# A change to a kernel

A Trainium2 kernel in Tile. Each change is traced through the code before it is run; then its result is given, and at the end why.

## The inputs

From the reference program:

~~~python
D_MODEL = 1024
BATCH = 1
SEQ = 1024
DEPTH = 2
DEC_BATCH = 1
DEC_SEQ = 64
PAST_LEN = 128
CHUNK = 64
N_META = 16
N_MIXERS = 2
N_GDN_LAYERS = (DEPTH + 1) // 2
N_RWKV_LAYERS = DEPTH // 2
EPS = 1e-6
D_FF = -(-8 * D_MODEL // (3 * 256)) * 256
GDN_HEADS = 8
GDN_DK = 128
GDN_DV = 128
GDN_KDIM = GDN_HEADS * GDN_DK
GDN_VDIM = GDN_HEADS * GDN_DV
GDN_QKV = 2 * GDN_KDIM + GDN_VDIM
GDN_IN = GDN_QKV + GDN_VDIM + 2 * GDN_HEADS
CONV_W = 4
RWKV_N = 64
RWKV_HEADS = D_MODEL // RWKV_N
D_DECAY_LORA = max(32, int(round(1.8 * D_MODEL ** 0.5 / 32)) * 32)
D_AAA_LORA = max(32, int(round(1.8 * D_MODEL ** 0.5 / 32)) * 32)
D_GATE_LORA = max(32, int(round(0.6 * D_MODEL ** 0.8 / 32)) * 32)
N_MU = 6
GN_EPS = 64e-5
kernel_name = 'hybrid_gdn_rwkv7_stream_step'
_first_inputs = setup_inputs
_narrow_inputs = setup_inputs
~~~

The reference program's inputs, by name, type and shape:

~~~text
x_prompt: float32 [1, 1024, 1024]
x_sample: float32 [1, 64, 1024]
cache_gdn_conv: float32 [1, 1, 3, 3072]
state_gdn: float32 [1, 1, 8, 128, 128]
cache_rwkv_shift: float32 [1, 1, 1, 1024]
state_rwkv: float32 [1, 1, 16, 64, 64]
meta_tokens: float32 [16, 1024]
norm_mix: float32 [2, 1024]
norm_ffn: float32 [2, 1024]
norm_final: float32 [1024]
gdn_w_in: float32 [1, 1024, 4112]
gdn_conv_w: float32 [1, 4, 3072]
gdn_a_log: float32 [1, 8]
gdn_dt_bias: float32 [1, 8]
gdn_o_norm: float32 [1, 128]
gdn_w_out: float32 [1, 1024, 1024]
rwkv_mu: float32 [1, 6, 1024]
rwkv_w0: float32 [1, 1024]
rwkv_w1: float32 [1, 1024, 64]
rwkv_w2: float32 [1, 64, 1024]
rwkv_a0: float32 [1, 1024]
rwkv_a1: float32 [1, 1024, 64]
rwkv_a2: float32 [1, 64, 1024]
rwkv_g1: float32 [1, 1024, 160]
rwkv_g2: float32 [1, 160, 1024]
rwkv_k_k: float32 [1, 1024]
rwkv_k_a: float32 [1, 1024]
rwkv_r_k: float32 [1, 16, 64]
rwkv_w_r: float32 [1, 1024, 1024]
rwkv_w_k: float32 [1, 1024, 1024]
rwkv_w_v: float32 [1, 1024, 1024]
rwkv_w_o: float32 [1, 1024, 1024]
rwkv_ln_w: float32 [1, 1024]
rwkv_ln_b: float32 [1, 1024]
ffn_w_gate: float32 [2, 1024, 2816]
ffn_w_up: float32 [2, 1024, 2816]
ffn_w_down: float32 [2, 2816, 1024]
~~~

## The kernel

This version passes the check below. Parts that the changes do not touch are left out, as marked.

~~~python
import math
from contextlib import ExitStack
import concourse.bass as bass
import concourse.tile as tile
from concourse import mybir
from concourse.masks import make_identity
from concourse._compat import with_exitstack
F32 = mybir.dt.float32
F32R = mybir.dt.float32r
AF = mybir.ActivationFunctionType
ALU = mybir.AluOpType
PSUM = bass.MemoryType.PSUM
DRAM = bass.MemoryType.DRAM
P = 128
D = 1024
KT = 8
T = 1104
LEAD = 16
SEQ = 1024
DEC = 64
SPL = LEAD + SEQ
FF = 2816
EPS = 1e-6
FULL = [(0, 336), (336, 384), (720, 384)]
LIVE = [(16, 320), (336, 384), (720, 384)]
L1, L2, L3, MV = 4, 3, 5, 2
KB, NI, IV, RE = 12, 4, 92, 20
CH, BU, TA = 28, 24, 16
@with_exitstack
def tile_trunk(ctx, tc, *aps, stages=("gdn", "ffn0", "rwkv", "ffn1"), dbg=None):
# ... lines 31 to 35 left out
    def uid(s):
        _n[0] += 1
        return f"{s}{_n[0]}"
    cp = ctx.enter_context(tc.tile_pool(name="cp", bufs=1))
    wp = None
    def set_wp(es, raw, wb):
        nonlocal wp
        wp = es.enter_context(tc.tile_pool(name=uid("wp"), bufs=wb, reuse_waits="tile"))
        rawb[0] = raw
# ... lines 45 to 47 left out
    def set_ps(es, **bufs):
        nonlocal pp, pb
        pb = bufs
        pp = es.enter_context(tc.tile_pool(name=uid("pp"), bufs=1, space=PSUM, reuse_waits="tile"))
    def psA():
        return pp.tile([P, 512], F32, tag="A", bufs=pb["A"], name=uid("psA"))
    def psB():
        return pp.tile([P, 512], F32, tag="B", bufs=pb["B"], name=uid("psB"))
    def psC():
        return pp.tile([P, 512], F32, tag="C", bufs=pb["C"], name=uid("psC"))
    ident = cp.tile([P, P], F32, name="ident")
    make_identity(nc, ident)
    ones_d = cp.tile([P, P], F32, name="ones_d")
    nc.vector.memset(ones_d, 1.0 / D)
    eps_t = cp.tile([P, 1], F32, name="eps_t")
    nc.vector.memset(eps_t, EPS)
    eps6 = eps_t
    qb_t = cp.tile([P, 1], F32, name="qb_t")
    nc.vector.memset(qb_t, -0.5 * math.log(128.0))
    ones_1 = cp.tile([P, P], F32, name="ones_1")
    nc.vector.memset(ones_1, 1.0)
    ones_v = cp.tile([P, P], F32, name="ones_v")
    nc.vector.memset(ones_v, 1.0 / 128)
    def lnexp_tables():
        nc_pre = tc.keep_in_program_order(nc.scalar.preload_act_table_set("natural_log_exp_and_others"))
        return tc.issue_after(nc_pre.ins)
    def pool(es, name, bufs=1, **kw):
        return es.enter_context(tc.tile_pool(name=uid(name), bufs=bufs, reuse_waits="tile", **kw))
    def split(h, l, src):
        nc.scalar.copy(h, src)
        nc.vector.tensor_tensor(l, src, h.bitcast(F32), ALU.subtract)
    def wunit(src):
        a = src.shape[1] if len(src.shape) == 3 else 1
        raw = wp.tile([P, D], F32, tag="raw", bufs=rawb[0], name=uid("raw"))
        dst = raw.rearrange("p (a b) -> p a b", a=a) if a > 1 else raw
        nc.sync.dma_start(dst, src)
        h = wp.tile([P, KT, P], F32R, tag="wh", name=uid("wh"))
        l = wp.tile([P, KT, P], F32R, tag="wl", name=uid("wl"))
        split(h.rearrange("p a b -> p (a b)"), l.rearrange("p a b -> p (a b)"), raw)
        return h, l
    def colunit(w, c0):
        return wunit(w[:, c0:c0 + P].rearrange("(k p) c -> p k c", p=P))
    def mm3(ps, w, x, ks, n, first=True, last=True):
        for k in ks:
            a = first and k == ks[0]
            z = last and k == ks[-1]
            nc.tensor.matmul(ps, w[0][:, k, :], x[0][:, k, :n], start=a, stop=False)
            nc.tensor.matmul(ps, w[0][:, k, :], x[1][:, k, :n], start=False, stop=False)
            nc.tensor.matmul(ps, w[1][:, k, :], x[0][:, k, :n], start=False, stop=z)
    par = cp.tile([P, 40], F32, name="par")
    with ExitStack() as es:
        set_ps(es, C=1)
        pst = pool(es, "pst")
        st = pst.tile([40, P], F32, name="st")
# ... lines 102 to 104 left out
        ps = psC()
# ... lines 106 to 110 left out
    def load_x(xT, done=()):
        with ExitStack() as es:
            xi = pool(es, "xi", 4)
            for i in range(9):
                t = xi.tile([P, D], F32, tag="xi", name=uid("xi"))
# ... lines 116 to 139 left out
    def rms(tp, xs, n):
        ps = psC()
        for q in range(2):
            sq = tp.tile([P, 4, 384], F32, tag="sq", bufs=2, name=uid("sq"))
            nc.scalar.activation(sq[:, :, :n], xs[:, 4 * q:4 * q + 4], AF.Square)
            for j in range(4):
                nc.tensor.matmul(ps[:, :n], ones_d, sq[:, j, :n], start=q + j == 0, stop=q * j == 3)
        r = tp.tile([P, 384], F32, tag="rs", bufs=2, name=uid("rs"))
        nc.scalar.activation(r[:, :n], ps[:, :n], AF.Ln, bias=eps_t)
        nc.scalar.activation(r[:, :n], r[:, :n], AF.Exp, scale=-0.5)
        return r
    def norm_split(tp, hp, xT, gam, c0, n):
        xs = xT[:, :, c0:c0 + n]
        r = rms(tp, xs, n)
        h = hp.tile([P, KT, n], F32R, tag=f"hnh{c0}", bufs=1, name=uid("hnh"))
        l = hp.tile([P, KT, n], F32R, tag=f"hnl{c0}", bufs=1, name=uid("hnl"))
        for q in range(4):
            y = tp.tile([P, 2, 384], F32, tag="hy", bufs=2, name=uid("hy"))
            for j in range(2):
                k = 2 * q + j
                nc.vector.scalar_tensor_tensor(y[:, j, :n], xs[:, k], gam[:, k:k + 1], r[:, :n], ALU.mult, ALU.mult)
            split(h[:, 2 * q:2 * q + 2, :n], l[:, 2 * q:2 * q + 2, :n], y[:, :, :n])
        return h, l
    def ffn(layer, xT, pieces, fin=None):
        wg, wu, wd = ins["ffn_w_gate"][layer], ins["ffn_w_up"][layer], ins["ffn_w_down"][layer]
        with ExitStack() as es:
# ... lines 166 to 170 left out
            for grp in range(11):
                hid = []
                for gi, (c0, n) in enumerate(pieces):
                    hid.append((tp.tile([P, 2, 384], F32R, tag="hh", bufs=4, name=uid("hh")),
                                tp.tile([P, 2, 384], F32R, tag="hl", bufs=4, name=uid("hl"))))
                for f in range(2):
# ... lines 177 to 182 left out
                    for gi, (c0, n) in enumerate(pieces):
# ... lines 184 to 186 left out
                        s = tp.tile([P, 384], F32, tag="sg", bufs=2, name=uid("sg"))
# ... lines 188 to 205 left out
    def final(tp, xT, gi):
# ... lines 207 to 212 left out
        while t0 < n:
# ... lines 214 to 217 left out
            blocks.append((t0, c, w, tp.tile([P, D], F32, tag="fo", bufs=4, name=uid("fo"))))
            t0 += w
        for q in range(2):
            yt = tp.tile([P, 4, 384], F32, tag="sq", bufs=2, name=uid("fy"))
# ... lines 222 to 229 left out
        for t0, c, w, o in blocks:
            dst = y_prompt[0, c - LEAD:c - LEAD + w] if c < SPL else y_sample[0, c - SPL:c - SPL + w]
            nc.sync.dma_start(dst, o[:w])
    def weaveg(*gens):
        st = [[0, n, q] for n, q in gens]
        while st:
            s = min(st, key=lambda e: e[0] / e[1])
            s[0] += 1
            try:
                next(s[2])
                yield
            except StopIteration:
                st.remove(s)
    def weave(*gens):
        for _ in weaveg(*gens):
            pass
    def upto(n, q):
        for _ in range(n):
            if next(q, 0) is not None:
                return
            yield
    def then(*gens):
        for q in gens:
            yield from q
    def base_inverse(tp, d, beta, res):
        a = tp.tile([P, 32, 32], F32, tag="b32a", bufs=1, name=uid("b32a"))
# ... lines 256 to 258 left out
        t = tp.tile([P, 32, 32], F32, tag="b32t", bufs=1, name=uid("b32t"))
        nc.gpsimd.memset(t, 0.0)
        nc.gpsimd.memset(t.rearrange("p i k -> p (i k)")[:, ::33], 1.0)
        for j in range(31):
            m = 31 - j
            u = tp.tile([P, 256], F32, tag="b32u", bufs=1, name=uid("b32u"))
# ... lines 265 to 270 left out
        tt = tp.tile([P, 32, 32], F32, tag="b32b", bufs=1, name=uid("b32tt"))
        nc.vector.transpose(tt.rearrange("p n i -> p i n"), t)
        tn = tp.tile([P, 32, 32], F32, tag="b32a", bufs=1, name=uid("b32tn"))
# ... lines 274 to 276 left out
    def gdn(hn, dr):
        w_in = ins["gdn_w_in"][0]
        with ExitStack() as es:
            gc = pool(es, "gc")
            cw = gc.tile([P, 97], F32, name="cw")
            cc = gc.tile([P, 3, 24], F32, name="cc")
            ob = gc.tile([P, 2, 72], F32, name="ob")
            qc = gc.tile([P, 9, 4, 8], F32, name="qc")
            egl = gc.tile([P, 8, 10], F32, name="egl")
            mk = gc.tile([P, 2, P], F32, name="mk")
# ... lines 287 to 291 left out
            dps = [gc.tile([P, 32, 32], F32, name=f"dp{i}") for i in range(1)]
            pre0 = [gc.tile([P, 387], F32, name=f"pre0{i}") for i in range(2)]
            for i in range(2):
                nc.gpsimd.memset(pre0[i][:, 0:51], 0.0)
            bcs = [gc.tile([P, 32], F32, name=f"bc{i}") for i in range(2)]
# ... lines 297 to 299 left out
            tfp = [gc.tile([P, 9, P], F32, name=f"tfp{i}") for i in range(2)]
            for i in range(2):
                nc.gpsimd.memset(tfp[i], 0.0)
            t64 = gc.tile([64, 8, 64], F32, name="t64")
            nc.gpsimd.memset(t64[0:32, :, 32:64], 0.0)
            sz0 = gc.tile([P, 384], F32, name="sz0")
            nc.gpsimd.memset(sz0[:, 0:48], 0.0)
            with ExitStack() as es2:
                gs = pool(es2, "gs")
                st = gs.tile([97, P], F32, name="gst")
# ... lines 310 to 314 left out
                st2 = gs.tile([72, P], F32, name="gst2")
# ... lines 316 to 319 left out
                raw = wp.tile([P, D], F32, tag="raw", bufs=rawb[0], name=uid("raw"))
# ... lines 321 to 324 left out
                wh = wp.tile([P, KT, P], F32R, tag="wh", name=uid("wh"))
                wl = wp.tile([P, KT, P], F32R, tag="wl", name=uid("wl"))
                split(wh.rearrange("p a b -> p (a b)"), wl.rearrange("p a b -> p (a b)"), raw)
                ga = gs.tile([8, T], F32, name="ga")
                gb = gs.tile([8, T], F32, name="gb")
# ... lines 330 to 334 left out
                dt = gs.tile([8, 2], F32, name="dt")
                nc.sync.dma_start(dt[:, 0:1], ins["gdn_dt_bias"].rearrange("o h -> h o"))
                nc.sync.dma_start(dt[:, 1:2], ins["gdn_a_log"].rearrange("o h -> h o"))
                nea = gs.tile([8, 1], F32, name="nea")
                nc.scalar.activation(nea, dt[:, 1:2], AF.Exp)
                nc.vector.tensor_scalar_mul(nea, nea, -1.0)
                qr = gs.tile([P, 1152], F32, name="qr")
                nc.gpsimd.memset(qr, 0.0)
                gg = gs.tile([8, 1152], F32, name="gg")
                nc.gpsimd.memset(gg[:, 0:48], 0.0)
                sp = gs.tile([8, T], F32, name="sp")
# ... lines 346 to 351 left out
                msk = gs.tile([8, 1152], F32, name="msk")
# ... lines 353 to 355 left out
                G = qr[0:8]
                nc.vector.tensor_tensor_scan(G, msk, gg, 0.0, ALU.mult, ALU.add)
                nc.sync.dma_start(dr["G"], G)
                bt = gs.tile([8, 1152], F32, name="bt")
# ... lines 360 to 364 left out
                eg = gs.tile([8, 1152], F32, name="eg")
# ... lines 366 to 384 left out
            def proj(c):
                u = colunit(w_in, c)
                for g, (c0, n) in enumerate(FULL):
                    ps = psA()
                    mm3(ps[:, :n], u, hn[g], range(KT), n)
                    yield g, n, ps
            def sigm(dst, src):
                nc.scalar.activation(dst, src, AF.Exp, scale=-1.0)
                nc.scalar.activation(dst, dst, AF.Ln, bias=1.0)
                nc.scalar.activation(dst, dst, AF.Exp, scale=-1.0)
            def conv_silu(s, h):
                f = s * 8 + h
                prev = None
                for g, n, ps in proj(f * P):
                    if g == 0:
                        pre = pre0[f % 2]
                        nc.scalar.copy(pre[:, 51:387], ps[:, :336])
                        L = 384
                    else:
                        pre = tp.tile([P, 390], F32, tag="pre", bufs=2, name=uid("pre"))
                        nc.gpsimd.tensor_copy(pre[:, 0:3], prev[:, 384:387])
                        if g == 1:
                            nc.scalar.copy(pre[:, 3:387], ps[:, :384])
                            L = 384
                        else:
# ... lines 410 to 412 left out
                            L = 387
# ... lines 414 to 417 left out
                    acc = tp.tile([P, 390], F32, tag="acc", name=uid("acc"))
# ... lines 419 to 422 left out
                    sg = tp.tile([P, 390], F32, tag="sg", name=uid("sg"))
                    sigm(sg[:, :L], acc[:, :L])
                    sil = tp.tile([P, 384], F32, tag=f"sil{s}", bufs=1, name=uid("sil"))
# ... lines 426 to 431 left out
            def l2n(sil, dst, bias):
                sq = tp.tile([P, 384], F32, tag="sq", name=uid("sq"))
                nc.scalar.activation(sq, sil, AF.Square)
                ps = psC()
                nc.tensor.matmul(ps[:, :384], ones_1, sq, start=True, stop=True)
                rn = tp.tile([P, 384], F32, tag="rn", name=uid("rn"))
                nc.scalar.activation(rn, ps[:, :384], AF.Ln, bias=eps_t)
                nc.scalar.activation(rn, rn, AF.Exp, scale=-0.5, bias=bias)
                nc.vector.tensor_tensor(dst, sil.rearrange("p (w c) -> p w c", c=P),
                                        rn.rearrange("p (w c) -> p w c", c=P), ALU.mult)
            def dv(k, g, h):
                return dr[k][3 * g:3 * g + 3, :, h].rearrange("w p c -> p w c")
            def tokmaj(src3, col, dst):
                ps = psB()
                v = ps.rearrange("p (a b) -> p a b", a=4)
                for j in range(3):
                    nc.tensor.transpose(v[:, j], src3[j], ident)
                o = tp.tile([P, 3, P], F32, tag="tk", bufs=2, name=uid("tk"))
                nc.vector.tensor_tensor(o, v[:, 0:3], col.unsqueeze(2).to_broadcast([P, 3, P]), ALU.mult)
                nc.sync.dma_start(dst, o)
            for hp in range(4):
                ats = []
                dp, bc = dps[0], bcs[hp % 2]
                for hh in range(2):
                    h = 2 * hp + hh
                    kq = [tp.tile([P, 3, 2, P], F32, tag="kq", bufs=3, name=uid("kq")) for _ in range(3)]
                    at = tp.tile([P, 9, P], F32, tag="at", bufs=3, name=uid("at"))
# ... lines 459 to 464 left out
                    for g, sil in conv_silu(0, h):
                        l2n(sil, kq[g][:, :, 1], qb_t)
                        gbc = tp.tile([P, 3, P], F32, tag="gbc", name=uid("gbc"))
                        nc.sync.dma_start(gbc, dr["G"][h:h + 1, g * 384:(g + 1) * 384].to_broadcast([P, 384])
                                          .rearrange("p (w c) -> p w c", c=P))
                        eu = tp.tile([P, 3, P], F32, tag="eu", name=uid("eu"))
                        qg = tp.tile([P, 3, P], F32, tag="qg", name=uid("qg"))
# ... lines 472 to 481 left out
                        ex = tp.tile([P, 3, P], F32, tag="eu", name=uid("eu"))
# ... lines 483 to 487 left out
                        qk = tp.tile([P, 3, P], F32, tag="qk", name=uid("qk"))
# ... lines 489 to 501 left out
                def late(hp):
                    for h in (2 * hp, 2 * hp + 1):
# ... lines 504 to 507 left out
                        for g, n, ps in proj(3072 + h * P):
                            sg = tp.tile([P, 390], F32, tag="sg", name=uid("sg"))
                            sigm(sg[:, :n], ps[:, :n])
                            sz = sz0 if g == 0 else tp.tile([P, 384], F32, tag="sz", bufs=2, name=uid("sz"))
# ... lines 512 to 514 left out
                def inv(hp, ats, dp, bc):
                    bT = tp.tile([P, 32], F32, tag="bT", bufs=1, name=uid("bT"))
# ... lines 517 to 520 left out
                    for hh in range(2):
# ... lines 522 to 539 left out
                        v1 = tp.tile([P, 9, 32], F32, tag="v1", bufs=1, name=uid("v1"))
# ... lines 541 to 560 left out
                        v2 = tp.tile([P, 8, 64], F32, tag="v2", bufs=1, name=uid("v2"))
# ... lines 562 to 571 left out
            for i, dst in enumerate((p_conv, s_conv)):
                ps = psB()
                nc.tensor.transpose(ps[:72, :P], ob[:, i], ident)
                o = tp.tile([72, P], F32, tag="sq", name=uid("oc"))
# ... lines 576 to 580 left out
    def gdn_chain(dr, dx, xT):
# ... lines 582 to 584 left out
        with ExitStack() as es:
            tp = pool(es, "gch", 2)
            ss = tp.tile([P, 8, P], F32, tag="ss", bufs=1, name="gss")
            nc.sync.dma_start(ss, ins["state_gdn"][0, 0].rearrange("h k v -> k h v"))
            S_ = [None, None]
            for g, (c0, n) in enumerate(FULL):
                yh = tp.tile([P, KT, 384], F32R, tag="yh", name=uid("gyh"))
                yl = tp.tile([P, KT, 384], F32R, tag="yl", name=uid("gyl"))
                for w in range(3 * g, 3 * g + 3):
                    t = {}
                    for k in ("VB", "TT", "KN", "KD", "QK", "QG", "SZ"):
                        if w == 0 and k in ("KN", "QG"):
                            continue
                        t[k] = tp.tile([P, 8, P], F32, tag="l" + k, name=uid(k))
                        nc.sync.dma_start(t[k], dr[k][w])
                    for hf in range(2):
                        hs = range(4 * hf, 4 * hf + 4)
                        hsl = slice(4 * hf, 4 * hf + 4)
                        S = S_[hf]
                        if w == 0:
                            pw = t["VB"][:, hsl]
                        else:
# ... lines 607 to 614 left out
                            pw = tp.tile([P, 4, P], F32, tag="pw", name=uid("pw"))
# ... lines 616 to 622 left out
                        vn = tp.tile([P, 4, P], F32, tag="vn", name=uid("vn"))
                        nc.scalar.copy(vn, pv)
                        if w < 8:
# ... lines 626 to 629 left out
                            s2 = tp.tile([P, 4, P], F32, tag=f"S{hf}", name=uid("S"))
# ... lines 631 to 637 left out
                        else:
                            for i, dst in enumerate((p_gst, s_gst)):
# ... lines 640 to 644 left out
                                s2 = tp.tile([P, 4, P], F32, tag=f"S{hf}", name=uid("S"))
# ... lines 646 to 658 left out
                        sq = tp.tile([P, 512], F32, tag="sq", name=uid("sq"))
# ... lines 660 to 662 left out
                        r = tp.tile([P, 512], F32, tag="rn", name=uid("rn"))
# ... lines 664 to 672 left out
    def oproj(w, hl, xT, c0, n):
        for m in range(KT):
            u = colunit(w, m * P)
            ps = psC()
            mm3(ps[:, :n], u, hl, range(KT), n)
            nc.vector.tensor_tensor(xT[:, m, c0:c0 + n], xT[:, m, c0:c0 + n], ps[:, :n], ALU.add)
    def outproj(w, dy, xT, pieces):
        with ExitStack() as es:
            tp = pool(es, "op", 2)
            for g, (c0, n) in enumerate(pieces):
                y = tp.tile([P, KT, 384], F32, tag="oy", bufs=1, name=uid("oy"))
                nc.sync.dma_start(y[:, :, :n], dy[:, :, g * 384 + 384 - n:(g + 1) * 384].rearrange("f p c -> p f c"))
                h = tp.tile([P, KT, 384], F32R, tag="oh", name=uid("oh"))
                l = tp.tile([P, KT, 384], F32R, tag="ol", name=uid("ol"))
                for q in range(4):
                    split(h[:, 2 * q:2 * q + 2, :n], l[:, 2 * q:2 * q + 2, :n], y[:, 2 * q:2 * q + 2, :n])
                oproj(w, (h, l), xT, c0, n)
    def rwkv_consts(rc):
        c = {}
        st = rc.tile([112, P], F32, name="rst")
# ... lines 693 to 708 left out
        prm = rc.tile([P, 112], F32, name="prm")
        ps = psB()
# ... lines 711 to 713 left out
    def rwkv(hnp, xs_, dx, dr, rc, col, prm, pc):
        dr["A"] = dp_.tile([8, P, 1152], F32, name="rA")
        dr["TT"] = dp_.tile([6, P, 24, 64], F32, name="rTT")
        dr["PQ"] = dp_.tile([8, P, 1152], F32, name="rPQ")
        dr["SW"] = dp_.tile([8, P, 18, 65], F32, name="rSW")
        plb = rc.tile([P, 8, 18], F32, name="plb")
# ... lines 720 to 725 left out
            def pre(g):
                c0, n = FULL[g]
                nc.sync.dma_start(dx[:, :, c0:c0 + n], xT[:, :, c0:c0 + n])
                with lnexp_tables():
                    xs = xT[:, :, c0:c0 + n]
                    r = rms(np_, xs, n)
                    for k in range(KT):
                        nc.vector.scalar_tensor_tensor(xs[:, k], xs[:, k], g_mix[1][:, k:k + 1], r[:, :n], ALU.mult, ALU.mult)
                if g == 2:
                    es2.close()
# ... lines 736 to 741 left out
    def inverses(ip, dr, ids):
        HR = (slice(0, 64), slice(64, 128))
        ttf = ip.tile([P, 24, 64], F32, tag="ttfo", bufs=1, name=uid("ttfo"))
        nc.gpsimd.memset(ttf, 0.0)
        dp = ip.tile([P, 32, 32], F32, tag="rdp", bufs=1, name=uid("rdp"))
        nc.gpsimd.memset(dp[:, 24:32], 0.0)
        def rtmp(tag, bufs=2):
            return ip.tile([P, 384], F32, tag=tag, bufs=bufs, name=uid(tag))
        aos = [None] * 6
        def grams(i):
            ao = aos[i] = ip.tile([P, 24, 32], F32, tag="ao", name=uid("ao"))
# ... lines 753 to 770 left out
        def inverse(i):
            ao = aos[i]
            a = ip.tile([P, 32, 32], F32, tag="b32a", bufs=1, name=uid("b32a"))
            nc.vector.transpose(a.rearrange("p i j -> p (i j)"), dp.rearrange("p n i -> p i n"))
            t = ip.tile([P, 32, 32], F32, tag="b32t", bufs=1, name=uid("b32t"))
            nc.gpsimd.memset(t, 0.0)
            nc.gpsimd.memset(t.rearrange("p i k -> p (i k)")[:, ::33], 1.0)
            for j in range(31):
                m = 31 - j
                w = ip.tile([P, 256], F32, tag="b32u", bufs=1, name=uid("b32u"))
# ... lines 781 to 786 left out
            tt = ip.tile([P, 32, 32], F32, tag="b32b", bufs=1, name=uid("b32tt"))
            nc.vector.transpose(tt.rearrange("p n i -> p i n"), t)
            tn = ip.tile([P, 32, 32], F32, tag="b32a", bufs=1, name=uid("b32tn"))
# ... lines 790 to 795 left out
            for nb in range(2):
# ... lines 797 to 802 left out
                v1 = ip.tile([P, 12, 32], F32, tag="v1", bufs=1, name=uid("v1"))
# ... lines 804 to 827 left out
    def rwkv_a(hnp, col, prm, pc, plb, dr, pre):
        C = math.exp(-0.5)
        with ExitStack() as es:
            rp = pool(es, "ra0")
            omu = rp.tile([P, 48], F32, name="omu")
            o = pc["rwkv_mu"]
            nc.vector.tensor_scalar(omu, prm[:, o:o + 48], -1.0, 1.0, ALU.mult, ALU.add)
            ka1 = rp.tile([P, 8], F32, name="ka1")
            o = pc["rwkv_k_a"]
            nc.vector.tensor_scalar(ka1, prm[:, o:o + 8], -1.0, 1.0, ALU.mult, ALU.add)
            bd1 = rp.tile([P, P], F32, name="bd1")
# ... lines 839 to 841 left out
            ev0 = [rp.tile([P, 384], F32, name=f"ev0{i}") for i in range(2)]
# ... lines 843 to 846 left out
            def mix(s, g, tg, k0=0, nk=KT):
                tp, tag, w = tg
                c0, n = FULL[g]
                h = tp.tile([P, nk, w or n], F32R, tag=tag + "h", bufs=KT // nk, name=uid("mxh"))
                l = tp.tile([P, nk, w or n], F32R, tag=tag + "l", bufs=KT // nk, name=uid("mxl"))
# ... lines 852 to 854 left out
                for k in range(k0, k0 + nk):
                    d = mp.tile([P, 384], F32, tag="md", name=uid("md"))
# ... lines 857 to 868 left out
            def store(ps, n, g, f, name, func=AF.Copy, bias=0.0):
# ... lines 870 to 879 left out
                else:
# ... lines 881 to 883 left out
                    else:
                        e = mp.tile([P, 384], F32, tag="ev", name=uid("ev"))
# ... lines 886 to 892 left out
            def dense(s, w, post, pre=None):
                m = [None] * 3
                def prep(g):
                    m[g] = mix(s, g, (mp, f"mx{g}", 0))
                for fs in [(0, 1, 2), (3,), (4,), (5,), (6, 7)]:
                    us = [colunit(w, f * P) for f in fs]
                    if fs[0] == 0:
                        if pre:
                            pre(0)
                        prep(0)
                        if pre:
                            pre(1)
                    for g in range(3):
                        n = FULL[g][1]
                        for f, u in zip(fs, us):
                            ps = psA()
                            mm3(ps[:, :n], u, m[g], range(KT), n)
                            post(ps, n, g, f)
                            if f == 0 and g < 2:
                                prep(g + 1)
                                if pre and g == 0:
                                    pre(2)
                            yield
            def lora(lp, tags, s, w1, w2, name, func, func2, bias):
                hid = []
                R = w1.shape[1]
                w1v = w1.rearrange("(k p) c -> p k c", p=P)
                def rep(src, nrep):
                    raw = wp.tile([P, D], F32, tag="raw", bufs=rawb[0], name=uid("raw"))
                    m = src.shape[2]
                    for i in range(nrep):
                        nc.sync.dma_start(raw.rearrange("p (k c) -> p k c", k=KT)[:, :, i * m:(i + 1) * m], src)
                    h = wp.tile([P, KT, P], F32R, tag="wh", name=uid("wh"))
                    l = wp.tile([P, KT, P], F32R, tag="wl", name=uid("wl"))
                    split(h.rearrange("p a b -> p (a b)"), l.rearrange("p a b -> p (a b)"), raw)
                    return h, l
                def rep2(src, nrep):
                    raw = wp.tile([P, D], F32, tag="raw", bufs=rawb[0], name=uid("raw"))
                    m = src.shape[0]
                    for i in range(nrep):
                        nc.sync.dma_start(raw[i * m:(i + 1) * m], src)
                    return raw
                def stage1():
                    us = [rep(w1v, 2)] if R == 64 else [rep(w1v[:, :, 0:128], 1), rep(w1v[:, :, 128:160], 4)]
                    for t in tags:
                        hid.append(lp.tile([P, T], F32R, tag=t, bufs=1, name=uid("hid")))
                    for g, (c0, n) in enumerate(FULL):
# ... lines 940 to 948 left out
                        for ui, ps in enumerate(pss):
                            t = lp.tile([P, 384], F32, tag="lt", bufs=1, name=uid("lt"))
# ... lines 951 to 966 left out
                def stage2():
                    if R == 64:
                        raw = rep2(w2, 2)
                        h = wp.tile([P, KT, P], F32R, tag="wh", name=uid("wh"))
                        l = wp.tile([P, KT, P], F32R, tag="wl", name=uid("wl"))
                        split(h.rearrange("p a b -> p (a b)"), l.rearrange("p a b -> p (a b)"), raw)
                        terms = [(h, hid[0]), (l, hid[0])]
                    else:
                        h, l = wunit(w2[0:128])
                        raw = rep2(w2[128:160], 4)
                        h2 = wp.tile([P, KT, P], F32R, tag="wh", name=uid("wh"))
# ... lines 978 to 992 left out
            with ExitStack() as es2:
                lp = pool(es2, "rl", 2)
                sv0 = [lp.tile([P, 6, 65], F32, tag=f"sv0{i}", bufs=1, name=f"sv0{i}") for i in range(2)]
                sv1 = [lp.tile([P, 6, 65], F32, tag=f"sv1{i}", bufs=1, name=f"sv1{i}") for i in range(2)]
# ... lines 997 to 1011 left out
            sm = tp.tile([P, 6, 65], F32, tag="sm", bufs=1, name="sm")
            nc.gpsimd.memset(sm, 1.0)
            nc.gpsimd.memset(sm[:, :, 0:1], 0.0)
            kk0 = [tp.tile([P, 384], F32, tag=f"kk0{i}", bufs=1, name=f"kk0{i}") for i in range(2)]
            k20 = [tp.tile([P, 384], F32, tag=f"k20{i}", bufs=1, name=f"k20{i}") for i in range(2)]
            for t in kk0 + k20:
                nc.gpsimd.memset(t[:, 0:48], 0.0)
            def tmp(tag, shape=None):
                return tp.tile(shape or [P, 384], F32, tag=tag, name=uid(tag))
            def load(tag, k, f, g):
                t = tmp(tag)
                nc.sync.dma_start(t, dr[k][f, :, g * 384:(g + 1) * 384])
                return t
            def c3(t):
                return t.rearrange("p (c t) -> p c t", t=64)
            def post_k(ps, n, g, f):
                o = 384 - n
                A = load("l0", "A", f, g)
# ... lines 1030 to 1043 left out
                nc.vector.tensor_tensor_scan(sw, sm.rearrange("p a b -> p (a b)"), sw, 0.0, ALU.mult, ALU.add)
                pe, pi, pq = tmp("pe"), tmp("pi"), tmp("pq")
                nc.scalar.activation(c3(pe), l[:, :, 0:64], AF.Exp, scale=-C)
                nc.scalar.activation(c3(pi), l[:, :, 1:65], AF.Exp, scale=C)
                nc.scalar.activation(c3(pq), l[:, :, 1:65], AF.Exp, scale=-C)
                nc.gpsimd.tensor_copy(plb[:, f, 6 * g:6 * g + 6], c3(pq)[:, :, 63])
                cs = slice(g * 384, (g + 1) * 384)
                nc.sync.dma_start(dr["PQ"][f, :, cs], pq)
                nc.vector.tensor_tensor(pe, kk, pe, ALU.mult)
                nc.sync.dma_start(dr["KR"][0, f, :, cs], pe)
                bh, kh = tmp("bh"), tmp("kh")
                nc.vector.tensor_tensor(bh, A, pi, ALU.mult)
                nc.sync.dma_start(dr["BK"][0, f, :, cs], bh)
                nc.vector.tensor_tensor(kh, k2, pi, ALU.mult)
                nc.sync.dma_start(dr["BK"][1, f, :, cs], kh)
            for i, (dst, c) in enumerate(((p_shift, SPL), (s_shift, T))):
                t8 = tp.tile([P, 8], F32, tag="t8", bufs=1, name=f"t8{i}")
                nc.vector.tensor_copy(t8, hnp[:, :, c])
                ps = psC()
                nc.tensor.transpose(ps[:8, :P], t8, ident)
                o8 = tp.tile([8, P], F32, tag="o8", bufs=1, name=f"o8{i}")
# ... lines 1065 to 1071 left out
            rt0 = ip.tile([P, 384], F32, tag="rt0", bufs=1, name="rt0")
            nc.gpsimd.memset(rt0[:, 0:48], 0.0)
            def rtmp(tag, bufs=2):
                return ip.tile([P, 384], F32, tag=tag, bufs=bufs, name=uid(tag))
            def post_r(ps, n, g, f):
                o = 384 - n
                cs = slice(g * 384, (g + 1) * 384)
                pq, kh, V = rtmp("pq"), rtmp("kh"), rtmp("l0")
                nc.sync.dma_start(pq, dr["PQ"][f, :, cs])
                nc.sync.dma_start(kh, dr["BK"][1, f, :, cs])
                nc.sync.dma_start(V, dr["V"][f, :, cs])
                rt = rt0 if g == 0 else rtmp("kk")
                nc.vector.tensor_tensor(rt[:, o:], ps[:, :n], pq[:, o:], ALU.mult)
                nc.sync.dma_start(dr["KR"][1, f, :, cs], rt)
                rb = rtmp("k2", 1)
                nc.vector.scalar_tensor_tensor(rb, rt, col("rwkv_r_k", f), kh, ALU.mult, ALU.mult)
                pn = psC()
                nc.tensor.matmul(pn[:, :384], bd1, rb, start=True, stop=True)
                bv = rtmp("bv", 1)
                nc.vector.tensor_tensor(bv, pn[:, :384], V, ALU.mult)
                nc.sync.dma_start(dr["BV"][f, :, cs], bv)
            with lnexp_tables():
                weave((24, dense(0, ins["rwkv_w_r"][0], post_r)), (IV, inverses(ip, dr, range(NI))))
    def rwkv_b(col, plb, dr):
        HR = (slice(0, 64), slice(64, 128))
        w_o = ins["rwkv_w_o"][0]
        with ExitStack() as es:
            set_wp(es, 2, 1)
            tp = pool(es, "rb", 2)
            def one(shape, name):
                return tp.tile(shape, F32, tag=name, bufs=1, name=name)
            bd64, cen = one([P, P], "bd64"), one([P, P], "cen")
            nc.gpsimd.memset(bd64, 0.0)
            nc.gpsimd.memset(bd64[0:64, 0:64], 1.0 / 64)
            nc.gpsimd.memset(bd64[64:128, 64:128], 1.0 / 64)
            nc.vector.tensor_tensor(cen, ident, bd64, ALU.subtract)
            mk = one([P, 2, 64], "rmk")
            nc.gpsimd.memset(mk, 1.0)
            for r in HR:
# ... lines 1111 to 1113 left out
            mkb = mk.unsqueeze(1).to_broadcast([P, 3, 2, 64])
            gne = one([P, 1], "gne")
            nc.vector.memset(gne, 64e-5)
            Sk = [one([P, 4, 64], f"Sk{i}") for i in range(2)]
            for i in range(2):
                nc.gpsimd.memset(Sk[i], 0.0)
            ss = one([P, 8, 64], "ss")
            sst = tp.tile([P, 8, 64], F32, tag="kb", bufs=KB, name="sst")
            nc.sync.dma_start(sst, ins["state_rwkv"][0, 0].rearrange("(f q) i j -> (q i) f j", q=2))
# ... lines 1123 to 1127 left out
            def build(g, hf, half, B):
                cs = slice(g * 384 + 192 * half, g * 384 + 192 * half + 192)
                if half == 0:
                    B["t"] = tp.tile([P, 24, 64], F32, tag="ttf", name=uid("ttf"))
                    nc.sync.dma_start(B["t"], dr["TT"][2 * g + hf])
                W = B["W"][half] = tp.tile([P, 2, 3, 4, 64], F32, tag="W", bufs=KB // 4, name=uid("W"))
                for ff in range(4):
                    f = 4 * hf + ff
                    kb = tp.tile([P, 2, 2, 192], F32, tag="kb", bufs=KB, name=uid("kb"))
                    mb = tp.tile([P, 3, 64], F32, tag="mb", bufs=KB, name=uid("mb"))
                    bt = tp.tile([P, 3, 128], F32, tag="bt", bufs=KB, name=uid("bt"))
                    B["u"][half].append((kb, mb, bt))
                    bk = tp.tile([P, 3, 2, 64], F32, tag="bk", bufs=3, name=uid("bk"))
                    V = tp.tile([P, 192], F32, tag="V", bufs=2, name=uid("V"))
                    for q, r in enumerate(HR):
                        for a in range(2):
                            nc.sync.dma_start(bk[r, :, a ^ q], dr["BK"][a, f, r, cs].rearrange("p (c t) -> p c t", t=64))
                    for q, r in enumerate(HR):
                        nc.sync.dma_start(kb[r, q], dr["KR"][:, f, r, cs].rearrange("a p c -> p a c"))
                    nc.sync.dma_start(V, dr["V"][f, :, cs])
                    pt = [psB(), psB()]
                    pg = [p[:, :384].rearrange("p (c a t) -> p c a t", a=2, t=64) for p in pt]
                    for i in range(3):
                        c = slice(64 * i, 64 * i + 64)
                        for q, r in enumerate(HR):
                            nc.tensor.matmul(pg[q][r, i, 1], bk[r, i, q], kb[r, q, 1, c], start=True, stop=True)
                        for q, r in enumerate(HR):
                            nc.tensor.matmul(pg[q][HR[1 - q], i], bk[r, i, 1 - q], kb[r, q, :, c], start=True, stop=True)
                    for q, r in enumerate(HR):
                        o = HR[1 - q]
                        nc.vector.tensor_tensor(mb[r], pg[q][r, :, 1], mk[r, 1:2].to_broadcast([64, 3, 64]), ALU.mult)
                        nc.vector.tensor_tensor(kb[o, q].rearrange("p a (c t) -> p c a t", t=64), pg[q][o], mkb[o], ALU.mult)
                    yield
                    pt = psB()
                    v = pt[:, :384].rearrange("p (c n) -> p c n", n=128)
                    for i in range(3):
                        for a in range(2):
                            nc.tensor.matmul(v[HR[a], i], bk[:, i, a], ident, start=True, stop=True)
                    nc.scalar.copy(bt, v)
                    yield
                    ps = psB()
                    for i in range(3):
                        c = slice(64 * i, 64 * i + 64)
                        for q, r in enumerate(HR):
                            nc.tensor.matmul(ps[HR[1 - q], c], V[:, c], ident[:, r], start=True, stop=True)
                    for q in range(2):
                        o = HR[1 - q]
                        nc.scalar.copy(W[o, q, :, ff], ps[o, :192].rearrange("p (c t) -> p c t", t=64))
                    yield
            def put_state(S, hf, dst):
                ps = psA()
                for ff in range(4):
                    for r in HR:
                        nc.tensor.matmul(ps[r, ff * 64:ff * 64 + 64], S[r, ff], ident[r, r], start=True, stop=True)
                so = tp.tile([P, 4, 64], F32, tag="so", bufs=1, name=uid("so"))
                nc.scalar.copy(so.rearrange("p f v -> p (f v)"), ps[:, :256])
                nc.sync.dma_start(dst[0, 0, 8 * hf:8 * hf + 8].rearrange("(f q) i j -> (q i) f j", q=2), so)
            def psv():
                return psA()[:, :256].rearrange("p (f v) -> p f v", v=64)
            def chain(i, g, hf, B, half):
                ysb = B["y"][half] = tp.tile([P, 4, 3, 64], F32, tag="ysb", bufs=3, name=uid("ysb"))
                ttf = B["t"]
                W = B["W"][half]
# ... lines 1191 to 1194 left out
                for cc in range(3):
                    c = 3 * half + cc
                    t = slice(64 * cc, 64 * cc + 64)
                    if g == 2 and c == 5:
                        for q, r in enumerate(HR):
                            nc.vector.tensor_copy(W[r, q, cc], ss[r, 4 * hf:4 * hf + 4])
# ... lines 1201 to 1204 left out
                    pm = tp.tile([P, 4, 64], F32, tag="pm", name=uid("pm"))
                    nc.scalar.copy(pm, pv)
                    pl = plb[:, 4 * hf:4 * hf + 4, 6 * g + c:6 * g + c + 1].to_broadcast([P, 4, 64])
                    sd = tp.tile([P, 4, 64], F32, tag="sd", name=uid("sd"))
# ... lines 1209 to 1226 left out
                    tmp = tp.tile([P, 4, 64], F32, tag="st", name=uid("st"))
# ... lines 1228 to 1242 left out
            def tail(g, hf, B):
                yy = [tp.tile([P, 4, 384], F32R, tag=t, bufs=1, name=uid(t)) for t in ("yh", "yl")]
                n = LIVE[g][1]
                o = 384 - n
                cs = slice(g * 384 + o, (g + 1) * 384)
                for ff in range(4):
                    f = 4 * hf + ff
                    bv = tp.tile([P, 384], F32, tag="lbv", bufs=2, name=uid("lbv"))
                    nc.sync.dma_start(bv[:, :n], dr["BV"][f, :, cs])
                    gt = tp.tile([P, 384], F32, tag="lgt", bufs=2, name=uid("lgt"))
                    nc.sync.dma_start(gt[:, :n], dr["GT"][f, :, cs])
                    pc_ = psC()
                    m = 192 - o
                    for a, b, h in ((0, m, 0), (m, n, 1)):
                        nc.tensor.matmul(pc_[:, a:b], cen, B["y"][h][:, ff].rearrange("p c t -> p (c t)")[:, 192 - (b - a):],
                                         start=True, stop=True)
                    rs = tp.tile([P, 384], F32, tag="gsq", bufs=1, name=uid("gsq"))
                    nc.scalar.activation(rs[:, :n], pc_[:, :n], AF.Square)
                    yield
                    ps = psC()
                    nc.tensor.matmul(ps[:, :n], bd64, rs[:, :n], start=True, stop=True)
                    rs = rs[:, :n]
                    nc.scalar.activation(rs, ps[:, :n], AF.Ln, bias=gne)
                    nc.scalar.activation(rs, rs, AF.Exp, scale=-0.5)
                    nc.vector.scalar_tensor_tensor(rs, pc_[:, :n], col("rwkv_ln_w", f), rs, ALU.mult, ALU.mult)
                    nc.vector.scalar_tensor_tensor(rs, rs, col("rwkv_ln_b", f), bv[:, :n], ALU.add, ALU.add)
                    nc.vector.tensor_tensor(rs, rs, gt[:, :n], ALU.mult)
                    split(yy[0][:, ff, :n], yy[1][:, ff, :n], rs)
                    yield
                c0 = LIVE[g][0]
                for mp in range(4):
                    u = wunit(w_o[512 * hf:512 * hf + 512, 256 * mp:256 * mp + 256].rearrange("(k p) c -> p k c", p=P))
                    wv = [t.rearrange("p (k m) c -> p k m c", m=2) for t in u]
                    for mm in range(2):
                        m = 2 * mp + mm
                        xt = tp.tile([P, 384], F32, tag="xt", bufs=4, name=uid("xt"))
                        nc.sync.dma_start(xt[:, :n], dr["X"][:, m, c0:c0 + n])
                        ps = psC()
                        mm3(ps[:, :n], (wv[0][:, :, mm], wv[1][:, :, mm]), yy, range(4), n)
                        nc.vector.tensor_tensor(xt[:, :n], xt[:, :n], ps[:, :n], ALU.add)
                        nc.sync.dma_start(dr["X"][:, m, c0:c0 + n], xt[:, :n])
                        yield
            def batch():
                return {"W": [None, None], "u": [[], []], "y": [None, None]}
            seq = [(g, hf) for g in range(3) for hf in range(2)]
            Bs = [batch() for _ in seq]
            def build2(i):
                return then(build(*seq[i], 0, Bs[i]), build(*seq[i], 1, Bs[i]))
            weave((1, build2(0)))
            rest = inverses(tp, dr, range(NI, 6)) if NI < 6 else None
            done = None
            for i, (g, hf) in enumerate(seq):
                gens = [(CH, then(chain(i, g, hf, Bs[i], 0), chain(i, g, hf, Bs[i], 1)))]
                if i < 5:
                    gens.append((BU, build2(i + 1)))
                if done:
                    gens.append((TA, done))
                if rest and i < NI - 1:
                    gens.append((RE, upto(RE, rest)))
                weave(*gens)
                done = tail(g, hf, Bs[i])
            for _ in done:
                pass
    gkeep = cp.tile([P, 81], F32, name="gkeep")
    dqc = cp.tile([P, 9, 8], F32, name="dqc")
    dp_ = ctx.enter_context(tc.tile_pool(name="dp", bufs=1, space=DRAM))
    dx = dp_.tile([P, KT, T], F32, name="dx")
    if "gdn" in stages:
        dr = {k: dp_.tile([9, P, 8, P], F32, name="d" + k) for k in ("KN", "VB", "KD", "QG", "TT", "QK", "SZ")}
        dr["G"] = dp_.tile([8, 1152], F32, name="dG")
        with ExitStack() as es:
# ... lines 1314 to 1316 left out
            with ExitStack() as es2:
                xp0 = pool(es2, "xp0")
                np_ = pool(es2, "nt", 2)
                xT = xp0.tile([P, KT, T], F32, name="xT0")
# ... lines 1321 to 1327 left out
    with ExitStack() as es:
        set_ps(es, B=1)
        col, prm, pc = rwkv_consts(rc)
    xs_ = ExitStack()
    xp = pool(xs_, "xp")
    xfull = xp.tile([P, KT, T + 1], F32, name="xT")
# ... lines 1334 to 1354 left out
    if "rwkv" in stages:
        rs_ = {k: dp_.tile([8, P, 1152], F32, name="r" + k) for k in ("V", "GT", "BV")}
        for k in ("KR", "BK"):
            rs_[k] = dp_.tile([2, 8, P, 1152], F32, name="r" + k)
# ... lines 1359 to 1364 left out
    with ExitStack() as es:
# ... lines 1366 to 1368 left out
        xT = xq.tile([P, KT, T], F32, name="xT2")
# ... lines 1370 to 1381 left out
_INS = ['x_prompt', 'x_sample', 'cache_gdn_conv', 'state_gdn', 'cache_rwkv_shift', 'state_rwkv', 'meta_tokens',
# ... lines 1383 to 1386 left out
_OUTS = [((1, 1024, 1024), 'float32'), ((1, 64, 1024), 'float32'), ((1, 1, 3, 3072), 'float32'),
# ... lines 1388 to 1390 left out
def kernel(**inputs):
# ... lines 1392 to 1398 left out
    for name in _INS:
        a = _np.ascontiguousarray(inputs[name])
        arrays[f"in_{name}_dram"] = a
        args.append(nc.dram_tensor(f"in_{name}_dram", a.shape, _mybir.dt.from_np(a.dtype), kind="ExternalInput").ap())
    for i, (shape, dtype) in enumerate(_OUTS):
        dt = _mybir.dt.from_np(_np.dtype(dtype))
        args.append(nc.dram_tensor(f"out_{i}_dram", shape, dt, kind="ExternalOutput").ap())
# ... lines 1406 to 1410 left out
~~~

## The check

Each version is built for the chip and then run in the instruction-level simulator with its race detector on. The run must end, and the outputs must be finite and agree with the reference within bounds. A version can fail by a data race, a semaphore race, a deadlock, NaN or inf, wrong values, a read of memory that it has not written, or a refusal by the build. The simulator fills memory that was never written with NaN and refuses most reads of bytes that still belong to an earlier tile. Tile gives a tile its slot at its first write; tiles of one tag take their slots in the order in which the code first writes them, while other ready work may be reordered; a deadlock over slots is found when the kernel is built.

## Change 1, to the kernel above

~~~diff
--- before.py
+++ after.py
@@ -24,7 +24,7 @@
 FULL = [(0, 336), (336, 384), (720, 384)]
 LIVE = [(16, 320), (336, 384), (720, 384)]
 L1, L2, L3, MV = 4, 3, 5, 2
-KB, NI, IV, RE = 12, 4, 92, 20
+KB, NI, IV, RE = 12, 2, 46, 23
 CH, BU, TA = 28, 24, 16
 @with_exitstack
 def tile_trunk(ctx, tc, *aps, stages=("gdn", "ffn0", "rwkv", "ffn1"), dbg=None):
~~~

### Trace

1. The diff has one hunk. `KB, NI, IV, RE = 12, 4, 92, 20` becomes `12, 2, 46, 23`. KB stays, so the tags "kb", "mb", "bt" and "W" keep their slot counts. NI sets `inverses(ip, dr, range(NI))` in rwkv_a, `inverses(tp, dr, range(NI, 6))` in rwkv_b, and the gate `i < NI - 1`. IV is a weave weight. RE is a weave weight and the count in `upto(RE, rest)`. The data concerned is `dr["TT"]`, a DRAM tile `[6, P, 24, 64]`.

2. IV first. `weaveg` picks `min(st, key=lambda e: e[0] / e[1])` and drops a generator only at StopIteration. So 46 is a pace, not a limit, and `weave((24, dense(...)), (IV, inverses(ip, dr, range(NI))))` still drains both. Inverses 0 and 1 finish in rwkv_a. The weight 92 for four inverses and 46 for two both give 23 steps per inverse. The yields themselves lie in left-out lines (grams and inverse are partly left out), so 23 is the figure the constants imply.

3. RE next. In `upto(n, q)` each pass does `next(q, 0)`. A yielded None leads to `yield`; the default 0 at exhaustion leads to return. After n passes upto ends while q stays unfinished. Unlike IV, RE is therefore a hard limit on the steps per batch: at most 23 calls of next on `rest`.

4. The gate before the change: i = 0, 1, 2 satisfy `i < 3`, giving 3 x 20 = 60 steps for inverses 4 and 5, which need about 46. They end by i = 2. The first reader of row 4 is `build2(4)`, appended at i = 3. The old constants close.

5. The gate after the change: `i < NI - 1` is `i < 1`. Trip i = 0 appends `(23, upto(23, rest))`. Trips i = 1 through 5 append none. `rest` now covers ids 2, 3, 4, 5, four inverses or about 92 steps, and receives 23.

6. Does anything else advance `rest`? After the gate come `weave(*gens)` and `done = tail(g, hf, Bs[i])`; after the loop, `for _ in done: pass` drains the tail only. The whole loop is printed, and `rest` occurs in it only at the gate. The remaining steps are never traced, so their instructions do not exist in the program. This is not an order Tile could mend.

7. Could 23 steps cover four inverses, about six each? The yields are not printed. Each inverse holds a 31-trip loop, a two-trip `nb` loop and a grams phase, and both old and new weights are multiples of 23 per inverse. At most one inverse, possibly with part of the next one's grams, is what 23 steps buy. Tag "ao" has the pool's two default buffers, and grams running ahead gives no finished inverse either.

8. Readers. `build` does `nc.sync.dma_start(B["t"], dr["TT"][2 * g + hf])`. Trip i = 0 builds batch 1, (0,1), row 1, written in rwkv_a. Trip i = 1 builds batch 2, (1,0), row 2, which is written if inverse 2 stores within its 23 steps. Trip i = 2 builds batch 3, (1,1), row 3. Trips i = 3 and i = 4 read rows 4 and 5. No traced store reaches rows 3, 4 and 5.

9. What do those bytes hold? `dr["TT"]` comes from the DRAM pool with bufs 1 under its own name, and only inverses is shown to fill it. Rows 0 and 1 are written, so the tile has writers. Rows 3 to 5 are fresh memory filled with NaN. The DMA that fills tag "ttf" has these bytes as its source.

10. Downstream, `chain` takes `ttf = B["t"]`; its matmul lines are partly left out. A NaN there, if no check stopped it, would go through PSUM to the state and to "ysb", then `cen` matmuls, Ln and Exp in tail, then `dr["X"]`, which feeds the last stage. The accumulation runs over whole operands, so the NaN is not masked.

11. Space and slots: range(2, 6) in rwkv_b uses the same tags with fixed bufs as range(4, 6), so SBUF does not grow. Slot order is shorter, and abandoning a generator leaves tiles unread without making later work wait on them. That question closes at the fixed `tag=..., bufs=1` calls.

12. Ranking: the missing stores of rows 3 to 5 hold on every schedule, given about 23 steps per inverse. Row 2 is marginal. The cause is a read of unwritten DRAM; the form expected to show first is NaN in chain and on to the outputs, with a direct report of an unwritten read as the nearest alternative. The forecast is a failure by NaN.

Verdict before the run: it produces NaN or inf (chance of passing: 4 in 100).

### Result

The version produced NaN or inf.

~~~text
NonfiniteError: rTT_15001 has 196608 nan elements, 100%
~~~

## Trying a fix

Steps 5, 6 and 8 found it. `rTT` is `dr["TT"]`; 196608 is 128 x 24 x 64, exactly one row, wholly unwritten. The message does not say which. `rest` must finish each row before its `build2(i + 1)`; both the gate and the cap of 23 must give way.

~~~diff
--- before.py
+++ after.py
@@ -1298,6 +1298,6 @@
                 if done:
                     gens.append((TA, done))
-                if rest and i < NI - 1:
-                    gens.append((RE, upto(RE, rest)))
+                if rest and i < 4:
+                    gens.append((RE, upto(3 * RE, rest)))
                 weave(*gens)
                 done = tail(g, hf, Bs[i])
~~~

The old 60 steps completed two inverses, so 69 in trip 0 should complete inverse 2 before trip 1 reads row 2, and 138 by trip 1 should cover all four. Weight 23 keeps the weave pace near the old one; surplus steps run alone. The remaining risk is a slot deadlock where inverses now share trips with `tail`, or an order in the left-out lines of `inverses`. Both look small. Chance of passing: 87 in 100.

The patched version passed the check.

The run confirms that the larger budget stores every row of `rTT` in time in the simulator; the patched version was not run on a chip. It is a cure, and NI stays 2. It gives up RE alone as the cap, which is now 69. "surplus steps run alone" holds only for the order in which the code is traced: Tile may still reorder ready work around them. That the cap of 23 must give way is unproven, since the gate alone was not run. Draining `rest` up to each row before its build is another place to mend.

## Why change 1 failed

A generator step that is not taken emits no instruction, so a step budget decides whether a store exists at all; this comes from the code, and the NaN fill from the check's text. Before the change, the gate i < 3 and the 60 steps protected rows 4 and 5, while rows 2 and 3 were already stored in rwkv_a.

A chip would be harmed too: the program has no store for the rows that `rest` did not reach, so it would compute with leftover DRAM bytes (not run).

The trace in hindsight. Steps 5 and 6 decided it: the gate shrinks to i = 0 and nothing else advances `rest`. The counts recomputed hold: 3 x 20 = 60, 23 against about 92, row 1 at i = 0, rows 2 to 5 at i = 1 to 4.

False: step 12, "expected to show first is NaN in chain"; the message names `rTT`, one whole source row, so it was met at the DRAM read, before chain.

The 23 steps per inverse (steps 2, 4, 5, 7) was inferred from IV, because the yields are left out. Step 9's claim about who stores TT and step 10's path through chain also rest on left-out lines. The results settle that some row was unwritten and that the patched version's budget suffices; they do not settle row 2, nor whether 23 steps in each of four trips would have been enough.

To carry over. When a change moves work between generators limited by a step budget, multiply the budget by the trips its gate admits, compare with the steps needed, and do this before each consumer's trip. Check whether anything drains the remainder.
